# A change to a kernel

A Trainium2 kernel in Tile. Each change is traced through the code before it is run; then its result is given, and at the end why.

## The inputs

From the reference program:

~~~python
D_MODEL = 1024
BATCH = 1
SEQ = 256
DEPTH = 2
HEAD_DIM = 64
N_SB = 6
N_DSA = 6
N_IDX = 8
IDX_DIM = 64
TOPK_MAX = 256
N_HG = 4
HG_DK = 128
HG_DV = 64
D_FF = 4 * D_MODEL
ROPE_THETA = 500000.0
ROT_DIM = HEAD_DIM // 4
Q_BLOCK = 128
HG_CHUNK = 64
EPS = 1e-6
F_MIN = 1e-12
NEG = -1e30
W_SB = N_SB * HEAD_DIM
W_DSA = N_DSA * HEAD_DIM
W_HF = N_HG * HG_DK
W_HV = N_HG * HG_DV
IDX_SCALE = (IDX_DIM * N_IDX) ** -0.5
SPLITS = (W_SB, W_SB, W_SB,
          W_DSA, HEAD_DIM, HEAD_DIM,
          N_IDX * IDX_DIM, IDX_DIM, N_IDX,
          W_HF, W_HF, W_HV, W_HV,
          D_MODEL, D_MODEL, D_MODEL)
D_IN = sum(SPLITS)
DEPTH_2 = 1
MEM_LEN = 256
GRID_W = 64
NA_HEADS = D_MODEL // (2 * HEAD_DIM)
NA_WIN_ROWS = 8
NA_WIN_COLS = 16
DIL_PAIRS = ((128, 1), (512, 4), (2048, 16))
DIL_GROUPS = len(DIL_PAIRS)
DIL_HEADS_PER_GROUP = D_MODEL // (4 * HEAD_DIM)
DIL_HEADS = DIL_GROUPS * DIL_HEADS_PER_GROUP
DIL_BLOCK = 128
MEM_HEADS = 4
T5_BUCKETS = 32
T5_MAX_DIST = 1024
def setup_inputs(seed=0):
    out = dict(first_inputs(seed))
    for name, value in second_inputs(seed + 1).items():
        if name != "x":
            out[name + "_2"] = value
    return out
def setup_inputs(seed=0):
    import zlib
    import numpy as np
    out = dict(_drawn_inputs(seed))
    spreads = {}
    factors = {'norm_mix': 3.234,
     'qn_dsa': 5.829,
     'kn_dsa': 6.961,
     'hgrn_lb': 3.562,
     'hgrn_onorm': 4.469,
     'g_mix_2': 8.0,
     'qk_gain_2': 4.251,
     't5_table_2': 4.041,
     'g_mem_2': 8.0,
     'b_r1_2': 64.0,
     'b_r2_2': 34.768,
     'na_rpb_2': 4.558,
     'g_ffn_2': 8.0}
    for name, (base, spread) in spreads.items():
        noise = np.random.default_rng([zlib.crc32(name.encode()), seed]).standard_normal(out[name].shape)
        drawn = base * np.exp(spread * noise) if base else spread * noise
        out[name] = jnp.asarray(drawn.astype(out[name].dtype))
    for name, factor in factors.items():
        out[name] = (out[name] * factor).astype(out[name].dtype)
    return out
~~~

## The kernel

This version passes the check below. Parts that the changes do not touch are left out, as marked.

~~~python
import math
from contextlib import ExitStack
import numpy as np
import concourse.bass as bass
import concourse.tile as tile
from concourse import mybir
from concourse._compat import with_exitstack
F32 = mybir.dt.float32
F32R = mybir.dt.float32r
BF16 = mybir.dt.bfloat16
U8 = mybir.dt.uint8
U32 = mybir.dt.uint32
# ... lines 13 to 17 left out
T = 256
D = 1024
EPS = 1e-6
NEG = -1e30
GONE = -3e38
BIG = 3e38
F_MIN = 1e-12
IDX_SCALE = (64 * 8) ** -0.5
LEVELS = (64, 32, 16, 8, 4, 2, 1)
NE = 32
CAP = 32
LIMIT = CAP
AT_OVERFLOW = 30
DIL = (1, 4, 16)
WINDOWS = (0, 8, 24, 32)
HG_RATE, DS_RATE, SB_RATE, NA_RATE, DIL_RATE = 3, 1.25, 1.5, 1, 1.25
WAIT_X = {"km": 4, "qa0": 4, "qa1": 4, "ka": 4, "qm": 4, "qd": 4, "kd": 4}
# ... lines 35 to 40 stand in the diff
def _constants():
    i = np.arange(128)
    c = {}
    c["ident"] = np.eye(128)
    c["suffix"] = i[:, None] >= i[None, :]
    c["ones"] = np.ones((128, 128))
    c["before"] = i[:, None] < i[None, :]
    c["sbneg"] = np.where(i[:, None] < i[None, :], 0.0, NEG)
    c["causal"] = i[None, :] <= i[:, None]
    c["causneg"] = np.where(i[None, :] <= i[:, None], 0.0, NEG)
    mats, sels = [], []
    for h in LEVELS:
        m = np.zeros((128, 128))
        for p in range(128):
# ... lines 55 to 73 left out
    near = [np.tile(np.where(win[16 * w:16 * w + 16, o:o + 32], 0.0, NEG), (4, 1)) for w, o in enumerate(WINDOWS)]
# ... lines 75 to 85 left out
    for g, dil in enumerate(DIL):
        reach[g * 4:g * 4 + 4, :511] = np.where((d % dil == 0) & (n <= 64 * dil), 0.0, NEG)
    c["reach"] = reach
    at, o = {}, 0
    order = [k for k in c if k not in LATE] + list(LATE)
    for k in order:
        at[k] = (o, c[k].shape[1])
        o += c[k].shape[1]
    return at, np.concatenate([np.asarray(c[k], np.float32) for k in order], axis=1)
# ... lines 95 to 97 left out
class Core:
    def __init__(self, tc, ctx, a, ring=4):
        self.tc, self.nc, self.a, self.ctx = tc, tc.nc, a, ctx
        nc = self.nc
        self.const = ctx.enter_context(tc.tile_pool(name="const", bufs=1))
        self.tiny = ctx.enter_context(tc.tile_pool(name="tiny", bufs=6))
        self.ring = ctx.enter_context(tc.tile_pool(name="ring", bufs=ring))
        self.dram = ctx.enter_context(tc.tile_pool(name="dram", bufs=1, space=bass.MemoryType.DRAM))
        self.psum = ctx.enter_context(tc.tile_pool(name="psum", bufs=8, space=PSUM))
        self.cst = self.const.tile([128, N_KEEP], F32, name="cst")
        self.cols = self.const.tile([128, N_COLS], F32, name="cols")
        self.rows = self.const.tile([128, N_ROWS], F32, name="rows")
# ... lines 110 to 113 left out
    def open_dense(self, low, high):
        pool = lambda ctx, name, bufs, **side: ctx.enter_context(
            self.tc.tile_pool(name=name, bufs=bufs, reuse_waits="tile", **side))
        self.p8 = pool(self.ctx, "p8", 3, side="right")
# ... lines 118 to 122 left out
        return self.p8.tile([128, 2048], dt, tag="s8", name=name)
    def t4(self, name, dt=F32):
        return self.p4.tile([128, 1024], dt, tag="s4", name=name)
    def t2(self, name, dt=F32):
        return self.p2.tile([128, 512], dt, tag="s2", name=name)
    def load_consts(self):
# ... lines 129 to 133 left out
        nc.sync.dma_start(self.cols, self.a["cols"])
    def load_later(self):
        nc, pin = self.nc, self.tc.keep_in_program_order
        pin(nc.gpsimd.dma_start(self.rows, self.a["rows"].to_broadcast([128, N_ROWS])))
        pin(nc.gpsimd.dma_start(self.cst[:, 128:], self.a["consts"][:, 128:N_KEEP]))
    def start(self, gen, rate=1):
        self.tasks.append([gen, rate, 0])
# ... lines 141 to 148 left out
    def until(self, reached):
        while not reached():
            assert self.tasks
            self.step()
    def run(self, chunks):
        for _ in self.stream(chunks):
            self.step()
        self.until(lambda: not self.tasks)
# ... lines 157 to 159 left out
    def ps(self, name="ps"):
        return self.psum.tile([128, 512], F32, tag="ps", name=name)
    def load(self, src, kt, n):
        w = self.ring.tile([128, 2048], F32, tag="w", name="w")
        v = w[:, :kt * n].rearrange("p (k n) -> p k n", n=n)
        if len(src.shape) == 2:
            self.nc.sync.dma_start(v, src.rearrange("(k p) n -> p k n", p=128))
        else:
            for g in range(src.shape[1]):
                m = src.shape[2]
                self.nc.sync.dma_start(v[:, :, g * m:g * m + m], src[:, g].rearrange("(k p) n -> p k n", p=128))
        return v
    def split(self, v):
        nc, k, n = self.nc, v.shape[1], v.shape[2]
        hi = self.split_p.tile([128, 1024], F32R, tag="hi", name="hi")
        lo = self.split_p.tile([128, 1024], F32R, tag="lo", name="lo")
        hi = hi[:, :k * n].rearrange("p (k n) -> p k n", n=n)
        lo = lo[:, :k * n].rearrange("p (k n) -> p k n", n=n)
        nc.scalar.activation(hi, v, AF.Copy)
# ... lines 179 to 195 left out
    def stream(chunks):
        cur = None
        for nxt in chunks:
# ... lines 199 to 204 left out
    def mark(act):
        yield
        act()
    def proj_rows(self, src, n, xs, kt, done, by_tile=False):
# ... lines 209 to 212 left out
        def chunk(k0, k1):
            w, cut = self.split_rows(src() if callable(src) else self.load(src[k0 * 128:k1 * 128], k1 - k0, n))
# ... lines 215 to 218 left out
            for i, (t, r) in enumerate(runs):
# ... lines 220 to 225 left out
                if r[1] == kt:
                    done(t, outs[t][:, :n])
# ... lines 228 to 230 left out
    def proj_cols(self, src, n, xs, kt, done, early=None):
# ... lines 232 to 238 left out
        def chunk(i):
            blocks = min(per, nb - i)
            v = self.load(src[:, i * 128:(i + blocks) * 128], kt, blocks * 128)
# ... lines 242 to 244 left out
            if early and i == 0:
                for j in range(blocks):
                    outs.append(self.ps()[:, :T])
                    products(outs[j], 0, ws[j], 0, early)
                    self.step()
                for j in range(blocks):
                    products(outs[j], 0, ws[j], early, kt)
                    done(j, outs[j][:, None, :])
                    yield
                return
            for j in range(blocks):
# ... lines 256 to 258 left out
                if j % 2 or j == blocks - 1:
                    done(i + j // 2 * 2, out[:, :j % 2 + 1])
# ... lines 261 to 263 left out
    def rstd(self, out, ms):
        nc = self.nc
        self.tc.keep_in_program_order(nc.gpsimd.tensor_scalar(out, ms, EPS, None, op0=ALU.add))
        self.tc.keep_in_program_order(nc.gpsimd.tensor_tensor(out, out, self.half[:, :out.shape[1]], op=ALU.pow))
    def small(self, n, name, dt=F32):
        return self.tiny.tile([128, n], dt, tag=f"{name}{n}", name=name)
    def x_parts(self):
        return [self.blocks(self.xt.tile([128, 8, T], F32R, tag=n, name=n)) for n in ("xh", "xl")]
# ... lines 272 to 274 left out
    def norm(self, gain):
        nc = self.nc
        parts, ready = [], set()
        def task(t):
# ... lines 279 to 282 left out
            xn = self.t4("xn")
            ms, rs = self.small(1, "ms"), self.small(1, "rs")
            nc.scalar.activation(xn, x, AF.Square, scale=1.0 / 32, accum_out=ms)
            self.rstd(rs, ms)
            for c in (slice(0, 512), slice(512, 1024)):
                nc.vector.tensor_scalar(xn[:, c], x[:, c], rs, None, op0=ALU.mult)
# ... lines 289 to 291 left out
            for k0 in range(0, 8, 4):
# ... lines 293 to 295 left out
                for m in range(4):
                    k = k0 + m
                    g = self.cols[:, gain + k:gain + k + 1]
                    nc.scalar.activation(xh[k][:, tok], ps[:, m], AF.Identity, scale=g)
                    nc.vector.scalar_tensor_tensor(xl[k][:, tok], ps[:, m], g, xh[k][:, tok], op0=ALU.mult, op1=ALU.subtract)
            ready.add(t)
        def get(t=None, k=8):
            self.until(lambda: ready >= ({0, 1} if t is None else {t}))
            return parts
        def start(t):
            g = task(t)
            next(g)
            self.start(g)
        get.start = start
        return get
    def late_norm(self, gain, rows=None, parts=None):
        nc = self.nc
        parts, ready = parts or [], []
        rows = rows or [self.x[:, t] for t in range(2)]
        def task(q):
# ... lines 316 to 320 left out
            for t in range(2):
                for m in range(2):
                    nc.tensor.transpose(ps[:, m, t * 128:t * 128 + 128], rows[t][:, (2 * q + m) * 128:(2 * q + m + 1) * 128],
                                        self.c("ident"))
            for m in range(2):
                k = 2 * q + m
                g = self.cols[:, gain + k:gain + k + 1]
                nc.scalar.activation(xh[k], ps[:, m], AF.Identity, scale=g)
                nc.vector.scalar_tensor_tensor(xl[k], ps[:, m], g, xh[k], op0=ALU.mult, op1=ALU.subtract)
            ready.append(q)
        def get(t=None, k=8):
            self.until(lambda: 2 * len(ready) >= k)
            return parts
        def factor(t, rs=None):
            junk = self.t4("junk")
            ms, rs = self.small(1, "ms"), rs or self.small(1, "rs")
            nc.scalar.activation(junk, rows[t], AF.Square, scale=1.0 / 32, accum_out=ms)
            self.rstd(rs, ms)
            return rs
# ... lines 340 to 342 left out
    def to_parts(self, hi, lo, ps):
        self.nc.scalar.activation(hi, ps, AF.Copy)
        self.nc.vector.tensor_sub(lo, ps, hi)
    def add_x(self, t, c0, ps, factor=None):
# ... lines 347 to 351 left out
    def heads_T(self, out, nb, get, wait=0, order=None):
        nc = self.nc
        for _ in range(wait):
            yield
        for b0 in range(0, nb, 2):
            m = min(2, nb - b0)
            ps = self.ps().rearrange("p (m t) -> p m t", m=2)
            for b in range(m):
                for t in range(2):
                    ins = nc.tensor.transpose(ps[:, b, t * 128:t * 128 + 128], get(t, b0 + b), self.c("ident"))
                    if b0 == b == t == 0:
                        self.tc.keep_in_program_order(ins)
            if order:
                for b in range(m):
                    nc.scalar.activation(out[:, b0 + b].rearrange(order[1], **order[2]),
                                         ps[:, b].rearrange(order[0], **order[2]), AF.Copy)
            else:
                nc.scalar.activation(out[:, b0:b0 + m], ps[:, :m], AF.Copy)
            yield
    def softmax(self, lg, raw=None):
        nc, m = self.nc, lg.shape[1]
        mx, sm, rc = self.small(m, "mx"), self.small(m, "sm"), self.small(m, "rc")
        src, scale = (lg, 1.0) if raw is None else (raw, 0.125)
        nc.vector.tensor_reduce(mx, src, axis=AX.X, op=ALU.max, negate=True)
        if raw is not None:
            nc.vector.tensor_scalar(mx, mx, scale, None, op0=ALU.mult)
        for j in range(m):
            self.act(lg[:, j], src[:, j], AF.Exp, bias=mx[:, j:j + 1], scale=scale, accum_out=sm[:, j:j + 1])
# ... lines 380 to 384 left out
    def table(self, name):
# ... lines 386 to 389 left out
        ins = self.tc.keep_in_program_order(load(name))
        for of in self.of_table:
# ... lines 392 to 405 left out
class Memory:
    def __init__(self, core, km, vm):
        self.k, self.nc, self.km, self.vm = core, core.nc, km, vm
    def load(self):
        k, a = self.k, self.k.a
        self.rows = [k.t4("mem") for _ in range(2)]
        for t in range(2):
            self.nc.scalar.dma_start(self.rows[t], a["mem"][t * 128:t * 128 + 128])
    def norm(self):
        k = self.k
        parts = [k.blocks(k.t8(n, F32R).rearrange("p (k t) -> p k t", t=T)) for n in ("memh", "meml")]
        self.xs = k.late_norm(C_MEM, self.rows, parts)
# ... lines 418 to 422 left out
        self.rs = [k.tiny.tile([128, 1], F32, tag="rs_mem", name="rs_mem", bufs=2) for _ in range(2)]
        for t in range(2):
            self.xs.factor(t, self.rs[t])
    def project(self):
        k, nc, a = self.k, self.nc, self.k.a
        raw = {}
        def done(t, ps):
# ... lines 430 to 435 left out
            ms, rs = k.small(4, "ms"), k.small(4, "rs")
# ... lines 437 to 445 left out
class First:
    def __init__(self, core, ctx):
        self.k, self.nc, tc = core, core.nc, core.tc
        self.t8, self.t4, self.t2 = core.t8, core.t4, core.t2
        self.once = ctx.enter_context(tc.tile_pool(name="once", bufs=1))
# ... lines 451 to 488 left out
        def tile(name):
            if name not in st:
                st[name] = self.t4(name).rearrange("p (h t) -> p h t", h=4)
            return st[name]
# ... lines 493 to 518 left out
    def hgrn(self, l, st):
# ... lines 520 to 523 left out
        for _ in range(WAIT_G):
# ... lines 525 to 531 left out
        for _ in range(WAIT_H):
# ... lines 533 to 550 left out
        def scale(t, lev):
# ... lines 552 to 615 left out
        ps = k.ps().rearrange("p (h t) -> p h t", h=4)
# ... lines 617 to 632 left out
        ms, rs = k.small(8, "ms"), k.small(8, "rs")
# ... lines 634 to 642 left out
        for _ in range(WAIT_O):
            yield
        hi = self.oT.tile([128, 2, T], F32R, name="hg_hi")
        lo = self.oT.tile([128, 2, T], F32R, name="hg_lo")
        ps = k.ps().rearrange("p (m t) -> p m t", m=2)
# ... lines 648 to 665 left out
    def dsa_project(self, l, w, xs):
        k, nc = self.k, self.nc
        st = {}
        def qk_done(i):
            def done(t, ps):
# ... lines 671 to 688 left out
        def i1_done(t, ps):
            if t == 0:
                st["iqk"] = [self.t4(f"iqk{t}") for t in range(2)]
                st["iw"] = self.once.tile([128, 2, 8], F32, name="iw")
            nc.scalar.activation(st["iqk"][t][:, :292], ps, AF.Copy)
        def i2_done(t, ps):
            x = st["iqk"][t]
            nc.scalar.activation(x[:, 292:576], ps[:, :284], AF.Copy)
# ... lines 697 to 705 left out
    def dsa(self, l, st):
        k, nc = self.k, self.nc
        iw, dv, qk = st["iw"], st["dv"], st["qk"]
        for _ in range(WAIT_I):
            yield
        iqT = self.once.tile([128, 5, T], F32, name="iqT")
        yield from k.heads_T(iqT, 5, lambda t, b: st["iqk"][t][:, b * 128:b * 128 + 128])
        dqT = self.t4("dqT").rearrange("p (b t) -> p b t", t=T)
        for t in range(2):
            x = qk[:, t, :7]
            nc.vector.tensor_mul(x, x, st["rs", t][:, :, None].to_broadcast([128, 7, 64]))
            for h0, h1, r in ((0, 6, R_QN), (6, 7, R_KN)):
                gain = k.rows[:, r + l * 64:r + l * 64 + 64]
# ... lines 719 to 721 left out
        score = [self.t2("score").rearrange("p (a n) -> p a n", a=2) for _ in range(2)]
        last = None
        def add(j, pss):
            for t, ps in enumerate(pss):
# ... lines 726 to 765 left out
        hi = self.oT.tile([128, 3, T], F32R, name="ds_hi")
        lo = self.oT.tile([128, 3, T], F32R, name="ds_lo")
        for t, pairs in ((0, (0, 1, 2)), (1, (0, 1)), (1, (2,))):
            n, m = 128 * (t + 1), len(pairs)
            tok = slice(t * 128, t * 128 + 128)
            ps = [k.ps()[:, :m * n].rearrange("p (m n) -> p m n", m=m) for _ in range(2)]
            for j, b in enumerate(pairs):
# ... lines 773 to 777 left out
            for odd in range(2):
                lg = self.t2("lg")[:, :m * n].rearrange("p (m n) -> p m n", m=m)
# ... lines 780 to 789 left out
            def values(b, pt):
                pv = k.ps()
                for kb in range(t + 1):
                    for odd in range(2):
                        nc.tensor.matmul(pv[odd * 64:odd * 64 + 64, :128], dv[:, kb], pt[:, kb * 2 + odd],
                                         start=kb == 0, stop=kb == t)
                k.to_parts(hi[:, b, tok], lo[:, b, tok], pv[:, :128])
            last = None
            for j, b in enumerate(pairs):
# ... lines 799 to 802 left out
                pt = self.t2("pt").rearrange("p (m n) -> p m n", m=4)
                nc.scalar.activation(pt[:, :2 * t + 2], ps[:, :2 * t + 2], AF.Copy)
                if last:
                    values(*last)
                last = b, pt
                for _ in range(WAIT_P):
                    yield
            values(*last)
        self.out["dsa"] = k.blocks(hi), k.blocks(lo)
    def sb_project(self, l, w, xs):
        k, nc = self.k, self.nc
        st = {}
        def qk_done(i, ps):
            if i == 0:
                k.until(lambda: "decays" in self.out)
                for name in ("sqT", "skT"):
                    st[name] = self.t4(name)[:, :768].rearrange("p (b t) -> p b t", t=T)
            for j0, j1 in ((i, i + 2),) if i != 2 else ((2, 3), (3, 4)):
                name, scale, o = ("sqT", 0.125, 0) if j0 < 3 else ("skT", 1.0, 3)
                nc.scalar.activation(st[name][:, j0 - o:j1 - o], ps[:, j0 - i:j1 - i], AF.Copy, scale=scale)
        def v_done(t, ps):
            if t == 0:
                st["v"] = self.t4("sv")[:, :768].rearrange("p (t n) -> p t n", t=2)
            nc.scalar.activation(st["v"][:, t], ps, AF.Copy)
# ... lines 827 to 829 left out
    def sb(self, l, st):
        k, nc = self.k, self.nc
        qT, kT, v = st["sqT"], st["skT"], st["v"]
        hi = self.oT.tile([128, 3, T], F32R, name="sb_hi")
        lo = self.oT.tile([128, 3, T], F32R, name="sb_lo")
        halves = [slice(0, 64), slice(64, 128)]
        for b in range(3):
# ... lines 837 to 842 left out
            for ps in qks:
                z, u = self.t2("z_")[:, :384], self.t2("u_")[:, :384]
# ... lines 845 to 849 left out
                k.act(u, u, AF.Exp, scale=-1.0)
# ... lines 851 to 855 left out
            for z, u in zip(zs, us):
                nc.vector.scalar_tensor_tensor(u, z, 0.0, u, op0=ALU.max, op1=ALU.add)
                uh, ul = (self.t2(n, F32R)[:, :384] for n in ("uh", "ul"))
                nc.scalar.activation(uh, u, AF.Copy)
                nc.vector.tensor_sub(ul, u, uh)
                parts.append((uh, ul))
            for _ in range(WAIT_U):
                yield
            suffix, ones = self.sums[:, 0], self.sums[:, 1]
            for z, ul in zip(zs, parts):
                suf = k.ps()
                for i, u in enumerate(ul):
                    nc.tensor.matmul(suf[:, :384], suffix, u, start=i == 0, stop=False)
                for i, u in enumerate(ul):
# ... lines 870 to 880 left out
    def mixer(self, l, xs, then):
# ... lines 882 to 885 left out
        def gate(b):
            def done(i, ps):
                if i == 0:
                    gates[b] = self.t8("gate").rearrange("p (n t) -> p n t", t=T)
                if switched:
                    k.sigmoid(gates[b][:, i:i + 2], ps)
                else:
                    nc.scalar.activation(gates[b][:, i:i + 2], ps, AF.Copy)
                    raw[b] = i + 2
            return k.proj_cols(w[:, 3784 + 1024 * b:4808 + 1024 * b], 1024, xs, 8, done)
        def branch(b, out, name, kt):
            def done(i, ps):
# ... lines 898 to 903 left out
                if i == 0:
                    hi, lo = ([self.t4(n, F32R).rearrange("p (k t) -> p k t", t=T) for _ in range(2)] for n in ("mh", "ml"))
                    mix["parts"] = k.blocks(*hi), k.blocks(*lo)
                    mix["tiles"] = hi, lo
                nc.vector.tensor_mul(g, g, ps)
                nc.vector.tensor_add(g, g, gates[1][:, i:i + 2])
                hi, lo = (v[i // 4][:, i % 4:i % 4 + 2] for v in mix["tiles"])
                k.to_parts(hi, lo, g)
            return k.proj_cols(a[name][l], 1024, lambda t=None, k=8: self.out[out], kt, done)
        def sigmoids(last):
            there = lambda: {"hg", "dsa", "sb"} <= set(self.out)
            if last:
                k.until(there)
# ... lines 917 to 923 left out
        chunks = self.dsa_project(l, w, xs)
        if l == 0:
            chunks += [k.mark(self.prepare)]
            chunks.insert(1, k.mark(self.load))
        chunks += self.hgrn_project(l, w, xs) + gate(2) + self.sb_project(l, w, xs) + gate(1)
        for i, chunk in enumerate(gate0):
            chunks += [chunk] + ([k.mark(lambda i=i: sigmoids(i == 3))] if i else [])
        chunks += branch(2, "hg", "w_br_hgrn", 2) + branch(1, "dsa", "w_br_dsa", 3) + branch(0, "sb", "w_br_sb", 3)
        for q in range(4):
            def done(t, ps, q=q):
                k.add_x(t, 256 * q, ps)
                if t:
                    then.start(q)
            chunks += k.proj_rows(a["w_out"][l][:, q * 256:q * 256 + 256], 256, lambda t=None, k=8: mix["parts"], 8, done)
        return chunks
    def mlp(self, l, xs, then, by_tile):
        k, nc, a = self.k, self.nc, self.k.a
        acc, square = [], []
        def factors():
            for t in range(2):
                rs = xs.factor(t)
                square.append(k.small(1, "square"))
                nc.gpsimd.tensor_tensor(square[t], rs, rs, op=ALU.mult)
        def pair(f):
            h = {}
            def up(i, ps):
                if i == 0:
                    for n in ("hh", "hl"):
                        h[n] = self.t4(n, F32R).rearrange("p (n t) -> p n t", t=T)
                m = ps.shape[1]
                r = self.t2("r").rearrange("p (m t) -> p m t", m=2)[:, :m]
                nc.scalar.activation(r, ps, AF.Relu)
                nc.vector.tensor_mul(r, r, ps)
                nc.scalar.activation(h["hh"][:, i:i + m], r, AF.Copy)
                nc.vector.tensor_sub(h["hl"][:, i:i + m], r, h["hh"][:, i:i + m])
            def down(k0):
                wd, _ = k.split_rows(k.load(a["w_down"][l][f * 512 + k0 * 128:][:256], 2, 1024))
# ... lines 961 to 967 left out
                for i, (t, c, kk) in enumerate(runs):
# ... lines 969 to 972 left out
                    if last and kk == 3:
                        k.add_x(t, c * 512, acc[t][c], square[t])
                        if by_tile and c:
                            then.start(t)
                        elif t and not by_tile:
                            then.start(2 * c)
                            then.start(2 * c + 1)
# ... lines 980 to 983 left out
        chunks, downs = [], []
        for f in range(8):
            up, down = pair(f)
            chunks += up + ([k.mark(factors)] if f == 0 else []) + downs
            downs = down
        return chunks + downs
class Second:
    def __init__(self, core, ctx):
        self.k, self.nc, tc = core, core.nc, core.tc
        pool = lambda name, bufs: ctx.enter_context(tc.tile_pool(name=name, bufs=bufs, reuse_waits="tile"))
        self.once = pool("once2", 1)
# ... lines 995 to 997 left out
        self.km = self.once.tile([128, 2, T], F32, name="km")
        self.vm = self.once.tile([128, 2, T], F32, name="vm")
    def prepare(self):
        k, nc, a = self.k, self.nc, self.k.a
        o = CONST_AT["bucket"][0]
        hot = k.t4("hot")
        nc.gpsimd.dma_start(hot, a["consts"][:, o:o + 1024])
        table = k.small(12, "t5")[:32]
        k.tc.keep_in_program_order(nc.gpsimd.dma_start(table, a["t5"]))
        ps = k.ps()[:12]
        nc.tensor.matmul(ps, table, hot[:32, :512], start=True, stop=True)
        bv = k.t2("bv")[:12]
        nc.vector.tensor_add(bv, ps, hot[:12, 512:])
        self.far = k.dram.tile([12, 128, 512], F32, name="bias_by_distance")
        nc.gpsimd.dma_start(self.far, bv[:, None, :].to_broadcast([12, 128, 512]))
        o = CONST_AT["window"][0]
        self.win = self.once.tile([128, 64], F32, name="win")
        nc.gpsimd.dma_start(self.win, a["consts"][:, o:o + 64])
    def near_bias(self, h):
        k, nc, src = self.k, self.nc, self.k.a["rpb"]
        b = self.bias.tile([128, 768], F32, tag="bias", name="near")[:, :512].rearrange("p (h t r c) -> p h t r c", h=2, t=2, r=4)
        col = 7 * 32
        for w in range(2):
            for r in range(4):
                p = w * 64 + r * 16
                off = src.offset + (h * 64 + 16 * w) * col + (3 - r) * 32
                nc.gpsimd.dma_start(b[p:p + 16].rearrange("p h t r c -> p (h t) (r c)"),
                                    bass.AP(tensor=src.tensor, offset=off, ap=[[col, 16], [32 * col, 4], [1, 128]]))
# ... lines 1026 to 1029 left out
    def far_bias(self, hh, t):
        src = self.far[:]
        b = self.bias.tile([128, 768], F32, tag="bias", name="far").rearrange("p (g n) -> p g n", g=3)
        self.nc.gpsimd.dma_start(b, bass.AP(tensor=src.tensor, offset=src.offset + hh * 128 * 512 + 255 - 128 * t,
                                            ap=[[511, 128], [4 * 128 * 512, 3], [1, T]]))
        return b
    def heads(self, src, n, xs, gain, out, name, by_tile=False, order=None):
# ... lines 1037 to 1039 left out
        def done(t, ps):
            if t == 0:
                x = k.t4("x_").rearrange("p (t n) -> p t n", t=2)
# ... lines 1043 to 1045 left out
            sq = k.t2("sq")[:, :n].rearrange("p (h n) -> p h n", n=64)
            nc.scalar.activation(x, p, AF.Copy, scale=self.rs[t])
            nc.scalar.activation(sq, x, AF.Square, scale=0.125)
            ms, rs = k.small(m, "ms"), k.small(m, "rs")
            nc.vector.tensor_reduce(ms, sq, axis=AX.X, op=ALU.add)
            k.rstd(rs, ms)
            g = k.rows[:, R_QK + gain * 64:R_QK + gain * 64 + 64]
            nc.vector.tensor_mul(x, x, rs[:, :, None].to_broadcast([128, m, 64]))
            nc.vector.tensor_mul(x, x, g[:, None, :].to_broadcast([128, m, 64]))
            if t:
                k.start(task())
        def task():
            for _ in range(WAIT_X[name[:2] + name[2:] * (name[0] == "q" and name[1] == "a")]):
                yield
            yield from k.heads_T(out(), n // 128, lambda t, b: st["x"][t][:, b * 128:b * 128 + 128], order=order)
            self.ready.add(name)
        return k.proj_rows(src, n, xs, 8, done, by_tile)
# ... lines 1063 to 1073 stand in the diff
        ps = k.ps().rearrange("p (m n) -> p m n", m=4)
        for j in range(n):
            ins = nc.tensor.transpose(ps[:, j], lg[:, j], k.c("ident"))
            if j == 0:
                k.tc.keep_in_program_order(ins)
        pt = k.t2("pt").rearrange("p (m n) -> p m n", m=4)
        nc.scalar.activation(pt[:, :n], ps[:, :n], AF.Copy)
        return pt
    def pair(self, b, qT, kT, v, logits, out):
        k, nc = self.k, self.nc
        halves = [slice(0, 64), slice(64, 128)]
        pss = [k.ps().rearrange("p (t n) -> p t n", t=2) for _ in range(2)]
        for t in range(2):
            for ps, half in zip(pss, halves):
                nc.tensor.matmul(ps[:, t], qT[half, b, t * 128:t * 128 + 128], kT[half, b], start=True, stop=True)
        lgs, rest = [], []
        for odd in range(2):
            lg = k.t2("lg").rearrange("p (t n) -> p t n", t=2)
# ... lines 1092 to 1098 left out
        for _ in range(WAIT_N):
# ... lines 1100 to 1102 left out
        for _ in range(WAIT_V):
            yield
        pv = k.ps()[:, :T]
# ... lines 1106 to 1112 left out
    def near_pair(self, b, q, kk, v, bias, out):
# ... lines 1114 to 1116 left out
        pss = [k.ps()[:, :256].rearrange("p (t n) -> p t n", t=2) for _ in range(2)]
        for t in range(2):
            for w in range(2):
                for ps, half in zip(pss, halves):
                    i = 2 * t + w
                    nc.tensor.matmul(ps[halves[w], t].rearrange("p (r c) -> p r c", r=4), q[half, b, i * 64:i * 64 + 64],
                                     grid(kk[half, b], WINDOWS[i], 32), start=True, stop=True)
        lg = k.t2("lg").rearrange("p (m n) -> p m n", m=4)
# ... lines 1125 to 1133 left out
        for _ in range(WAIT_N):
            yield
        pt = self.turned(lg, 4)
        for _ in range(WAIT_V):
            yield
        pv = k.ps()[:, :T]
# ... lines 1140 to 1143 left out
                                 start=True, stop=True)
        hi, lo = (x.rearrange("p (r i c) -> p i r c", i=4, c=16) for x in out)
        k.to_parts(hi, lo, pv.rearrange("p (i r c) -> p i r c", i=4, c=16))
        yield
    def chunks(self, xs, memory, load_ahead, before_last, then):
        k, nc, a = self.k, self.nc, self.k.a
        w = a["w_in_2"]
        done = set()
        made = {}
        def once(name, make):
            def get():
                if name not in made:
                    made[name] = make()
                return made[name]
# ... lines 1158 to 1164 stand in the diff
        vd = [once(f"vd{b}", lambda: k.t4("vd")[:, :768].rearrange("p (t n) -> p t n", t=2)) for b in range(2)]
        mix = once("mix", lambda: [k.t8(n, F32R).rearrange("p (k t) -> p k t", t=T) for n in ("mix_h", "mix_l")])
        far = {}
        def far_next(i):
            if i < 8 and i not in far:
                far[i] = self.far_bias(i // 4 * 2 + i % 2, i // 2 % 2)
        near = {0: self.near_bias(0)}
        def na():
            mh, ml = mix()
            yield from self.wait("qa0", "qa1", "ka")
            for b in range(4):
                if b < 3:
                    near[b + 1] = self.near_bias(2 * b + 2)
                yield from self.near_pair(b, qa(), ka(), vw(), near[b], (mh[:, b], ml[:, b]))
            done.add("na")
        def mem():
# ... lines 1181 to 1184 left out
            done.add("mem")
        def dilated(b, t):
# ... lines 1187 to 1192 left out
            p = [(k.ps().rearrange("p (g n) -> p g n", g=2), k.ps()[:, :T]) for _ in range(2)]
# ... lines 1194 to 1212 left out
            for _ in range(WAIT_D):
                yield
            yield from self.wait(f"vd{b}")
            v = vd[b]()
            pts = [[], []]
            for j in range(0, 6, 3):
                for odd in range(2):
                    pts[odd].append(self.turned(lgs[odd][:, j:j + 3], 3))
                yield
            pv = k.ps()[:, :128]
            for j in range(6):
                for odd in range(2):
                    n = slice((j // 2 * 2 + odd) * 64, (j // 2 * 2 + odd) * 64 + 64)
                    nc.tensor.matmul(pv[halves[odd]], v[:, j % 2, n], pts[odd][j // 3][:, j % 3], start=j == 0, stop=j == 5)
            k.to_parts(mh[:, 4 + b, tok], ml[:, 4 + b, tok], pv)
            yield
            done.add(f"dil{b}{t}")
        def factors():
# ... lines 1231 to 1252 stand in the diff
            chunks += self.heads(cols(1536), 384, xs, 2, qd[b], f"qd{b}")
# ... lines 1254 to 1260 stand in the diff
        def rows(k0):
            return lambda t=None, k=8: [Core.blocks(v)[k0:] for v in mix()]
        def out():
            k.until(lambda: "na" in done)
            load_ahead(["xh", "xl"])
            w_out[4, 1] = load_out(4, 512)
            load_ahead(["w", "w", "s4"])
        def last():
            k.until(lambda: {"dil00", "dil01", "dil10", "dil11", "mem"} <= done)
            before_last()
        def load_out(i, j):
            return k.load(a["w_out_2"][i * 128:i * 128 + 512, j:j + 512], 4, 512)
        def load(k0, c):
# ... lines 1274 to 1278 left out
        for k0 in (0, 4):
            chunks.append(k.mark(last if k0 else out))
            for c in range(2):
                def add(t, ps, c=c, k0=k0):
                    k.add_x(t, c * 512, ps)
                    if k0:
                        then(t, c)
                chunks += k.proj_rows(lambda k0=k0, c=c: load(k0, c), 512, rows(k0), 4, add, by_tile=k0 == 4)
        return chunks
class Experts:
# ... lines 1289 to 1294 left out
    def load_router(self, low):
# ... lines 1296 to 1298 left out
        k.tc.keep_in_program_order(nc.gpsimd.dma_start(self.w_r, k.a["w_r"].rearrange("(k p) n -> p k n", p=128)))
        for i in range(8):
            nc.gpsimd.tensor_scalar(self.w_r[:, i], self.w_r[:, i], k.cols[:, C_FFN2 + i:C_FFN2 + i + 1], None, op0=ALU.mult)
    def before_last(self, high):
        self.pools["wa"], self.pools["wb"] = (self.pool(high, name, 3) for name in ("ring_a", "ring_b"))
        self.tT = self.pools["wa"].tile([128, 2048], F32, tag="wa", name="tT").rearrange("p (k t) -> p k t", t=T)
        self.ms = self.k.tiny.tile([128, 2, 2], F32, tag="ms_x", name="ms_x", bufs=1)
        self.load(["wb", "w", "s4", "wb", "wb", "wa", "wa", "w"])
    def pool(self, ctx, name, bufs):
        side = "right" if ctx is self.low else "left"
        return ctx.enter_context(self.k.tc.tile_pool(name=name, bufs=bufs, reuse_waits="tile", side=side))
    def one(self, shape, name, dt=F32):
        return self.small.tile(shape, dt, name=name)
    def place(self, tag, name):
        n = 2 if tag == "s4" else 1
        return [self.pools[tag].tile([128, 2048 // n], F32, tag=tag, name=name).rearrange("p (k n) -> p k n", n=512) for _ in range(n)]
    def load(self, places=()):
        self.order += places
        while len(self.ready) < len(self.order) and self.loads < 6 * NE:
# ... lines 1318 to 1323 left out
            for j, v in enumerate(views):
                n = v.shape[1]
                for col in (slice(0, 256), slice(256, 512)) if self.loads == 6 * NE else (slice(0, 512),):
                    self.k.tc.keep_in_program_order(self.nc.sync.dma_start(v[:, :, col], w[:, j * n:j * n + n, col]))
# ... lines 1328 to 1330 left out
    def start(self, t, c):
        k, x = self.k, self.k.x[:, t, 512 * c:512 * c + 512]
        k.tc.keep_in_program_order(self.nc.scalar.activation(k.ps("junk"), x, AF.Square, scale=1.0 / 32,
                                                             accum_out=self.ms[:, c, t:t + 1]))
        k.start(self.columns(t, c))
    def columns(self, t, c):
        k, nc, pin = self.k, self.nc, self.k.tc.keep_in_program_order
# ... lines 1338 to 1340 left out
        ps = k.ps().rearrange("p (m t) -> p m t", m=4)
        for m in range(4):
            pin(nc.tensor.transpose(ps[:, m], k.x[:, t, (4 * c + m) * 128:(4 * c + m + 1) * 128], k.c("ident")))
        pin(nc.scalar.activation(self.tT[:, 4 * c:4 * c + 4, tok], ps, AF.Copy))
# ... lines 1345 to 1347 left out
        for m in range(4 * c, 4 * c + 4):
            pin(nc.tensor.matmul(self.logits[t], self.tT[:, m, tok], self.w_r[:, m], start=m == 0, stop=m == 7))
        self.steps += 1
    def route(self):
# ... lines 1352 to 1354 left out
        k.until(lambda: self.steps == 4)
# ... lines 1356 to 1365 left out
        rs2 = self.one([128, 2], "rs")
        v.tensor_add(rs2, self.ms[:, 0], self.ms[:, 1])
        k.rstd(rs2, rs2)
        rs = self.rs = [rs2[:, t:t + 1] for t in range(2)]
        lg, group, best = self.lg, self.group, self.best
        fine = lg[:, :, 11:43]
        for t in range(2):
            v.scalar_tensor_tensor(lg[:, t, 7:43], self.logits[t], rs[t], k.rows[:, R_BR:R_BR + 36], op0=ALU.mult, op1=ALU.add)
# ... lines 1374 to 1389 left out
        pp = [k.ps()[:, :NE] for _ in range(2)]
        nc.tensor.matmul(pp[0], k.c("before"), A[:, 0], start=True, stop=True)
        nc.tensor.matmul(pp[1], k.c("ones"), A[:, 0], start=True, stop=False)
        nc.tensor.matmul(pp[1], k.c("before"), A[:, 1], start=False, stop=True)
# ... lines 1394 to 1396 left out
        *_, self.first = self.gather(0)
# ... lines 1398 to 1411 left out
    def gather(self, q):
        k, nc, v = self.k, self.nc, self.nc.vector
        S = self.work.tile([128, 2, 4 * CAP], F32, tag="S", name="S")
        for t in range(2):
# ... lines 1416 to 1418 left out
            v.tensor_scalar(S[:, t], S[:, t], self.rs[t], None, op0=ALU.mult)
        xs = self.xs_p.tile([128, 8, 4 * CAP], F32, tag="xs", name="xs")
        for k0 in (0, 4):
# ... lines 1422 to 1426 left out
            for i in range(4):
                g = k.cols[:, C_FFN2 + k0 + i:C_FFN2 + k0 + i + 1]
                if i % 2:
                    v.tensor_scalar(xs[:, k0 + i], ps[:, i], g, None, op0=ALU.mult)
                else:
                    nc.scalar.activation(xs[:, k0 + i], ps[:, i], AF.Copy, scale=g)
            yield S, xs
    def gates(self, S, q):
# ... lines 1435 to 1440 left out
        ps = k.ps()[:, :T]
        for t in range(2):
            nc.tensor.transpose(ps[:, t * 128:t * 128 + 128], sg[:, t], k.c("ident"))
        out = self.work.tile([128, T], F32, tag="sgT", name="sgT")
        v.tensor_copy(out, ps)
        return out
    def overflow(self):
# ... lines 1448 to 1450 left out
        hs, ps, yp = [k.ps() for _ in range(2)], k.ps(), k.ps()
# ... lines 1452 to 1460 left out
        tT = tT.rearrange("p k n -> p (k n)").rearrange("p (k t) -> p k t", t=T)
        ga = self.y_p.tile([128, D], F32, tag="y4", name="ga")
        g, gT = ga[:, :512], ga[:, 512:]
        most_tokens = nc.values_load(count[:1], min_val=0, max_val=T)
        with tc.If(most_tokens > LIMIT):
# ... lines 1466 to 1470 left out
            with tc.For_i(0, NE, 1) as e:
                for t in range(2):
                    tok = slice(t * 128, t * 128 + 128)
                    for k0 in (0, 4):
                        for i, (w, name) in enumerate(((wa, "w1_2"), (wb, "w3_2"))):
                            nc.sync.dma_start(w, a[name][bass.ds(e, 1), k0 * 128:k0 * 128 + 512].rearrange("a (k p) n -> p (a k) n", p=128))
                            for kk in range(4):
                                gain = k.cols[:, C_FFN2 + k0 + kk:C_FFN2 + k0 + kk + 1]
                                nc.vector.tensor_scalar(w[:, kk], w[:, kk], gain, None, op0=ALU.mult)
                                nc.tensor.matmul(hs[i], tT[:, k0 + kk, tok], w[:, kk], start=k0 + kk == 0, stop=k0 + kk == 7)
                    nc.scalar.activation(g, hs[0], AF.Silu, scale=self.rs[t])
                    nc.vector.scalar_tensor_tensor(g, hs[1], self.rs[t], g, op0=ALU.mult, op1=ALU.mult)
# ... lines 1483 to 1485 left out
                    for c, w in enumerate((wa, wb)):
# ... lines 1487 to 1491 left out
    def run(self, out):
# ... lines 1493 to 1496 left out
        for e in range(NE):
# ... lines 1498 to 1523 left out
            nc.scalar.activation(gT, ps, AF.Copy)
# ... lines 1525 to 1527 left out
            def copy_y(yp, js, cs):
                for j in js:
                    dst, src = y[:, cs, j], yp[j * 32:j * 32 + 32, :cs.stop - cs.start]
                    if j // 2:
                        nc.vector.tensor_copy(dst, src)
                    else:
                        nc.scalar.activation(dst, src, AF.Copy)
            def sum_up(c):
                for t in range(2):
                    ins = nc.tensor.matmul(acc[t][c], sgT[:, t * 128:t * 128 + 128], y4[:, c * 512:c * 512 + 512],
                                           start=e == 3, stop=last)
                    if last:
                        k.tc.keep_in_program_order(ins)
# ... lines 1541 to 1566 left out
def _prepare(i):
    f = lambda n: np.ascontiguousarray(np.asarray(i[n]))
    by_part = lambda v: v.reshape(-1, 128).T
    a = {"x": f("x")[0]}
    a["cols"] = np.ascontiguousarray(np.concatenate(
        [by_part(f(n)) for n in ("norm_mix", "norm_mlp", "g_mix_2", "g_ffn_2", "g_mem_2", "hgrn_lb")], axis=1))
    a["rows"] = np.concatenate(
# ... lines 1574 to 1583 left out
    a["rpb"] = np.ascontiguousarray(np.stack(
        [rpb[:, :, o:o + 32] for o in (WINDOWS[c // 16] - c + 31 for c in range(64))], axis=1))
    return a
@with_exitstack
def tile_kernel(ctx: ExitStack, tc: tile.TileContext, a, out):
# ... lines 1589 to 1604 left out
    def chunks():
# ... lines 1606 to 1608 left out
        for layer in range(2):
            yield from first.mixer(layer, norms[2 * layer], norms[2 * layer + 1])
            if layer:
                yield core.mark(second_block)
            mlp = first.mlp(layer, norms[2 * layer + 1], norms[2 * layer + 2], not layer)
            if layer:
                mlp.insert(M_AT[2], core.mark(lambda: experts.load_router(low)))
                mlp.insert(M_AT[1], core.mark(lambda: memory[0].norm()))
                mlp.insert(M_AT[0], core.mark(lambda: memory[0].load()))
            yield from mlp
        yield from second[0].chunks(norms[4], memory[0].project(), experts.load, moe, experts.start)
    core.run(chunks())
# ... lines 1621 to 1636 left out
~~~

## The check

Each version is built for the chip and then run in the instruction-level simulator with its race detector on. The run must end, and the outputs must be finite and agree with the reference within bounds. A version can fail by a data race, a semaphore race, a deadlock, NaN or inf, wrong values, a read of memory that it has not written, or a refusal by the build. The simulator fills memory that was never written with NaN and refuses most reads of bytes that still belong to an earlier tile. Tile gives a tile its slot at its first write; tiles of one tag take their slots in the order in which the code first writes them, while other ready work may be reordered; a deadlock over slots is found when the kernel is built.

## Change 1, to the kernel above

~~~diff
--- before.py
+++ after.py
@@ -35,6 +35,7 @@
 WAIT_I, WAIT_O = 4, 7
 WAIT_G, WAIT_H, WAIT_P, WAIT_S, WAIT_U = 3, 2, 2, 0, 2
 WAIT_N, WAIT_V, WAIT_D = 3, 1, 1
+VA_AT = 1
 M_AT = 4, 12, 20
 C_MIX, C_MLP, C_MIX2, C_FFN2, C_MEM, C_LB, N_COLS = 0, 16, 32, 40, 48, 56, 64
 R_QN, R_KN, R_ON, R_QK, R_BR, N_ROWS = 0, 128, 256, 384, 768, 804
@@ -1063,11 +1064,13 @@
     def wait(self, *names):
         while not set(names) <= self.ready:
             yield
-    def values(self, src, n, xs, out, name=None):
+    def values(self, src, n, xs, out, name=None, then=None):
         def done(t, ps):
             if t:
                 self.ready.add(name)
-            self.nc.scalar.activation(out()[:, t], ps, AF.Copy, scale=self.rs[t])
+            self.nc.scalar.activation(out(t), ps, AF.Copy, scale=self.rs[t])
+            if then:
+                then(t)
         return self.k.proj_rows(src, n, xs, 8, done)
     def turned(self, lg, n):
         k, nc = self.k, self.nc
@@ -1158,7 +1161,7 @@
             return get
         blocks = lambda name, n: once(name, lambda: k.t4(name)[:, :n * T].rearrange("p (n t) -> p n t", n=n))
         qa, ka = blocks("qa", 4), blocks("ka", 4)
-        va = once("va", lambda: k.t4("va").rearrange("p (t n) -> p t n", t=2))
+        va = once("va", lambda: [k.t2("va") for _ in range(2)])
         vw = once("vw", lambda: k.t8("vw").rearrange("p (w n) -> p w n", w=4))
         qm = once("qm", lambda: k.t2("qm").rearrange("p (n t) -> p n t", n=2))
         qd, kd = ([blocks(f"{n}{b}", 3) for b in range(2)] for n in ("qd", "kd"))
@@ -1231,22 +1234,32 @@
             self.rs = [self.once.tile([128, 1], F32, name=f"rs_x{t}") for t in range(2)]
             for t in range(2):
                 xs.factor(t, self.rs[t])
-        def windows():
-            rows = k.dram.tile([T, 512], F32, name="va_rows")
-            pin = k.tc.keep_in_program_order
-            pin(nc.gpsimd.dma_start(rows.rearrange("(t p) n -> p t n", p=128), va()))
-            for i, c in enumerate(WINDOWS):
-                pin(nc.gpsimd.dma_start(vw()[:, i], rows.rearrange("(r c) n -> r c n", r=4)[:, c:c + 32]))
+        def windows(t):
+            if t == 0:
+                made["rows"] = k.dram.tile([T, 512], F32, name="va_rows")
+            rows, pin = made["rows"], k.tc.keep_in_program_order
+            pin(nc.gpsimd.dma_start(rows[t * 128:t * 128 + 128], va()[t]))
+            if t:
+                for i, c in enumerate(WINDOWS):
+                    pin(nc.gpsimd.dma_start(vw()[:, i], rows.rearrange("(r c) n -> r c n", r=4)[:, c:c + 32]))
         def first_ahead():
             kd[1](), vd[1]()
+            k.until(lambda: "na" in done)
             load_ahead(["s8", "s4", "s4"])
         start = lambda gen, rate=1: [k.mark(lambda: k.start(gen, rate))]
         chunks = [k.mark(factors)] + list(memory)
+        va_chunks = self.values(w[:, 1024:1536], 512, xs, lambda t: va()[t], then=windows)
+        if VA_AT == 0:
+            chunks += va_chunks
         for i in range(2):
+            if VA_AT == 1 and i:
+                chunks += va_chunks
             chunks += self.heads(w[:, i * 256:i * 256 + 256], 256, xs, 0, lambda i=i: qa()[:, 2 * i:2 * i + 2], f"qa{i}", by_tile=i == 0,
                                  order=("p (r i c) -> p r i c", "p (i r c) -> p r i c", dict(i=4, c=16)))
+        if VA_AT == 2:
+            chunks += va_chunks
         chunks += self.heads(w[:, 512:1024], 512, xs, 1, ka, "ka")
-        chunks += self.values(w[:, 1024:1536], 512, xs, va) + [k.mark(windows)] + start(na(), NA_RATE)
+        chunks += start(na(), NA_RATE)
         chunks += self.heads(w[:, 3840:4096], 256, xs, 4, qm, "qm") + start(mem(), NA_RATE)
         for b in range(2):
             cols = lambda o: w[:, o:o + 768].rearrange("r (g b n) -> r g b n", g=3, b=2)[:, :, b]
@@ -1254,7 +1267,7 @@
             chunks += self.heads(cols(2304), 384, xs, 3, kd[b], f"kd{b}")
             for t in range(2):
                 chunks += start(dilated(b, t), DIL_RATE)
-            values = self.values(cols(3072), 384, xs, vd[b], f"vd{b}")
+            values = self.values(cols(3072), 384, xs, lambda t, b=b: vd[b]()[:, t], f"vd{b}")
             if b:
                 values.insert(1, k.mark(first_ahead))
             chunks += values
~~~

### Trace

1. The diff, hunk by hunk.
- Constant `VA_AT = 1`: selects where the value chunks stand.
- `values`: `out` now takes `t`, and a hook `then(t)` runs after the ScalarE copy.
- `va`: one `t4` tile (tag s4, [128, 1024]) becomes two `t2` tiles (tag s2, [128, 512] each).
- `windows(t)`: DRAM tile `va_rows` [256, 512] is written in two DMAs of 128 rows. The four `vw` loads (tag s8) follow at t = 1.
- `first_ahead`: gains `k.until(lambda: "na" in done)` before `load_ahead(["s8", "s4", "s4"])`.
- Chunk order: the value projection moves from after `ka` to between `qa0` and `qa1`.
- The `vd` caller is adapted to `out(t)`.

2. `values`. `out(t)` is `va()[t]`, shape [128, 512], and `ps` is `outs[t][:, :n]` with n = 512. The shapes agree. The `vd` caller passes `lambda t, b=b: vd[b]()[:, t]`, shape [128, 384], with n = 384, and `b=b` binds the loop value. Is `self.rs` set before `done` reads it? `chunks = [k.mark(factors)] + list(memory)` puts `factors` ahead of every projection, and `va_chunks` are appended later. With `name=None`, `self.ready.add(None)` is matched by no `wait`.

3. Does building `va_chunks` before the `qa0` chunks issue anything early? `proj_rows` defines `chunk(k0, k1)`, which loads its weights inside the chunk, and the load runs when `stream` advances it. The return lines of `proj_rows` are left out. With `VA_AT = 1` the list is factors, memory, qa0, va, qa1, ka, start(na). `va_chunks` is added once, at i = 1. The branches for 0 and 2 are not taken.

4. `windows`, run by hand.
- t = 0: `va()` makes both s2 tiles. ScalarE writes `va[0]`, the DRAM tile is made, and the DMA writes rows 0..127 from `va[0]`.
- t = 1: ScalarE writes `va[1]` and the DMA writes rows 128..255.
- Old mapping `"(t p) n -> p t n"` put `va[p, t]` at row t·128 + p. The new slice `rows[t * 128:t * 128 + 128]` puts partition p at the same row.
- Is `made["rows"]` set before t = 1 reads it? That needs `done(0)` before `done(1)`. The other `done` hooks (`if t == 0: x = ...`) fix that order for `proj_rows`.
- The key "rows" does not collide with the `once` names qa, ka, va, vw, qm, qd0, qd1, kd0, kd1, vd0, vd1, mix.

5. The `vw` loads. `rows.rearrange("(r c) n -> r c n", r=4)` is [4, 64, 512]. With c = 0, 8, 24, 32 the slices are 0:32, 8:40, 24:56 and 32:64, all inside 64. Each load reads r = 0, 1 (rows 0..127, first DMA) and r = 2, 3 (rows 128..255, second DMA). Can a load see unwritten rows? The Trainium skill, "DMA: Bandwidth & Descriptors", says two DMAs on one queue are not ordered and the later one needs a wait on the earlier one's completion. `rows` is a pool tile, and both writes are traced before the reads (`if t:`), so Tile's read-after-write tracking makes each load wait for both writes. The two writes cover disjoint rows. All operands are SBUF or DRAM, with the same dtype on both sides.

6. Neighbours on the GpSimd queue. The pinned DMAs now stand before the pinned `rstd` operations of qa1 and ka. Can they block these in a cycle? The first two DMAs need only the ScalarE copies and a DRAM tile. The four `vw` loads need an s8 slot.

7. The s8 slots: `pool(self.ctx, "p8", 3)`, so three slots. Tiles of that tag in this block, up to the output projection, are `memh`, `meml`, `vw`, `mix_h`, `mix_l`, then one "s8" from `load_ahead`.
- `memh` and `meml` are read by the `memory` chunks, which precede va. The third slot is free once the last `gate` tile of the first block is read, which is long before.
- `vw` therefore takes a slot whose earlier holder is released by work upstream of va, none of which waits on the GpSimd DMAs.
- `mix()` is called at the head of `na`, started after ka. Order of making stays vw, mix_h, mix_l, which fills three slots.
- The fourth request, "s8" in `first_ahead`, needs `vw` released, that is the last `near_pair`. The new `until` places that pinned SP load after all of `na` in program order, so no instruction of `na` stands behind it.

8. Does `k.until(lambda: "na" in done)` end? `until` asserts `self.tasks` and steps them. `na` was started after ka and waits on "qa0", "qa1", "ka", each added by a `task()` that was started long before. It then runs four `near_pair` trips, b = 0..3, with finite yields, and adds "na". It needs no later chunk. If `na` is already done, the loop body never runs.

9. What else advances during that `until`? At b = 1, `dilated(1, 0)` and `dilated(1, 1)` are started and stop at `yield from self.wait(f"vd{b}")`, since "vd1" is added only in `done(1)` of the values chunks. Until then each holds four PSUM tiles while forming logits, and `lgs` tiles afterwards. The first values chunk may hold two open accumulators. Logit PSUM is released by the dilated tasks' own readers, whose lines are left out. `near_pair` needs two banks, then one, then one. These readers do not depend on vd, so banks return. The `lgs` tiles are held until vd1 exists; their tag and the slot count of p2 are in lines left out, so whether `lg` and `pt` of `na` find a slot cannot be summed. By then qm, qd0, kd0, vd0, qd1 and kd1 have been streamed since `na` started, so few or no steps of `na` remain.

10. The s2 slots at the new place. `va[0]` and `va[1]` live from their copy to their DMA. Around them live `sq` of qa0 and qa1, each released by its `tensor_reduce`. `va[1]` is made at t = 0 and first written at t = 1, and no chunk of its own makes an s2 tile in between. The release of `va[t]` depends only on the DMA of step 4. Tag s4 loses one tile, which lowers pressure. No tag grows in size, so SBUF use is unchanged.

11. Reads of `vw`: `near_pair(b, ..., vw(), ...)` in `na`, traced after ka, while the writes are traced before qa1. The removed `k.mark(windows)` carried no wait.

12. Weighing. Shapes, row mapping and write-before-read order close on printed lines. The riskiest new access is the `vw` load reading both halves of `va_rows`, closed by `if t:` after both writes to a tracked tile. The remaining risk is a slot deadlock on s2, s8 or PSUM from the changed interleaving. The s8 count closes, and the others rest on lines left out with no printed cycle. The version is expected to pass.

Verdict before the run: it passes the check (chance of passing: 77 in 100).

### Result

The version passed the check.

## Why change 1 passed

A near version deadlocked:

~~~text
DeadlockException: Deadlock detected!
Tile we_11450 (needed by I-11451, InstDMACopy from kernel.py::1335) is waiting for a slot of tag 's8' of pool 'p8' (bufs=3); all of that tag's slots are held by mix_h_10388, mix_l_10389, vw_10178.
Tile hi_11754 (needed by I-11756, InstActivation from kernel.py::179) is waiting for a slot of tag 'hi' (without tag= or offset=, a tile's tag is its name) of pool 'split' (bufs=4); all of that tag's slots are held by hi_11504, hi_11508, hi_11660, hi_11664.
If the tiles on a line above must be live at the same time, raise bufs= for their tag or give some of them another tag.
  line 1641, in kernel: with tile.TileContext(nc) as tc:
~~~

From that version to this one (the hunks that bear on the fault; 3 others are left out):

~~~diff
--- before.py
+++ after.py
@@ -1233,16 +1235,19 @@
             for t in range(2):
                 xs.factor(t, self.rs[t])
-        def windows():
-            rows = k.dram.tile([T, 512], F32, name="va_rows")
-            pin = k.tc.keep_in_program_order
-            pin(nc.gpsimd.dma_start(rows.rearrange("(t p) n -> p t n", p=128), va()))
-            for i, c in enumerate(WINDOWS):
-                pin(nc.gpsimd.dma_start(vw()[:, i], rows.rearrange("(r c) n -> r c n", r=4)[:, c:c + 32]))
+        def windows(t):
+            if t == 0:
+                made["rows"] = k.dram.tile([T, 512], F32, name="va_rows")
+            rows, pin = made["rows"], k.tc.keep_in_program_order
+            pin(nc.gpsimd.dma_start(rows[t * 128:t * 128 + 128], va()[t]))
+            if t:
+                for i, c in enumerate(WINDOWS):
+                    pin(nc.gpsimd.dma_start(vw()[:, i], rows.rearrange("(r c) n -> r c n", r=4)[:, c:c + 32]))
         def first_ahead():
             kd[1](), vd[1]()
+            k.until(lambda: "na" in done)
             load_ahead(["s8", "s4", "s4"])
         start = lambda gen, rate=1: [k.mark(lambda: k.start(gen, rate))]
         chunks = [k.mark(factors)] + list(memory)
-        va_chunks = self.values(w[:, 1024:1536], 512, xs, va) + [k.mark(windows)]
+        va_chunks = self.values(w[:, 1024:1536], 512, xs, lambda t: va()[t], then=windows)
         if VA_AT == 0:
             chunks += va_chunks
~~~

The weak place is tag s8, three slots by `pool(self.ctx, "p8", 3, side="right")`. While `na` runs, `vw`, `mix_h` and `mix_l` fill all three. `load_ahead(["s8", "s4", "s4"])` in `first_ahead` asks for a fourth, and `mix_h` and `mix_l` stay live until the output projection, so the load depends on `vw` being released after the last `near_pair`.

The near version's message shows that state: `we_11450` waits for s8, held by `mix_h_10388`, `mix_l_10389`, `vw_10178`. The expert load is a pinned `nc.sync.dma_start`. The message does not print the cycle. Likely, the remaining `near_pair` work stands behind the expert load, so `vw` is never released.

The rule comes from the message and the code: when all of a tag's slots are held, a tile gets a slot only when a holder has had its last use, so that holder's readers must not stand behind the waiting write. `k.until(lambda: "na" in done)` traces every reader of `vw` before the load.

The kernel before the change has the same `load_ahead` without the `until` and passes. What protected it is not printed. The `until` without the split of `va`: not run.

On a chip. No chip run of this version is shown, and a pass in the simulator leaves that open.

The trace in hindsight. Step 7 decided it: three s8 slots held by `vw`, `mix_h`, `mix_l`, with the fourth request placed after `na` by the new `until`. The near version's message names those three holders. 

Step 9's "few or no steps of `na` remain" was a guess; the near deadlock suggests readers of `vw` were still outstanding there. Steps 3, 4, 9 and 10 rested on left-out lines of `proj_rows`, `dilated` and the p2 slot count. The pass settles those doubts: no slot deadlock on s2 or PSUM in this build, and no race or unwritten read on `va_rows` in the simulator.

To carry over. When chunks are reordered around a prefetch into a tag whose slots are all held, name the holder that must be released and check that none of its readers stands behind the prefetch's first write.
